# A change to a kernel

A Trainium2 kernel in Tile. Each change is traced through the code before it is run; then its result is given, and at the end why.

## The inputs

From the reference program:

~~~python
D_MODEL = 1024
BATCH = 1
SEQ = 2048
DEPTH = 1
ATTN_HEADS = 4
ATTN_HEAD_DIM = 64
ATTN_V_DIM = 2 * ATTN_HEAD_DIM
ATTN_WIDTH = ATTN_HEADS * ATTN_V_DIM
QK_COLS = ATTN_HEADS * 2 * ATTN_HEAD_DIM
Q_BLOCK = 128
CONV_CHANNELS = D_MODEL // 2
CONV_WIDTH = 31
N_BRANCHES = 2
IN_COLS = 2 * QK_COLS + ATTN_WIDTH + 2 * CONV_CHANNELS + N_BRANCHES * D_MODEL
N_GROUPS = 4
EXPERTS_PER_GROUP = 8
N_EXPERTS = N_GROUPS * EXPERTS_PER_GROUP
EXPERT_FF = D_MODEL // 2
TOP_K = 2
MOE_BLOCK = 128
PLE_DIM = 256
EPS = 1e-6
kernel_name = "hybrid_diffattn_conformer_hmoe_block"
~~~

The reference program's inputs, by name, type and shape:

~~~text
x: float32 [1, 2048, 1024]
p: float32 [1, 1, 2048, 256]
norm_mix: float32 [1, 1024]
w_in: float32 [1, 1024, 4608]
b_conv_in: float32 [1, 1024]
b_gate: float32 [1, 2048]
q_norm: float32 [1, 2, 64]
k_norm: float32 [1, 2, 64]
lambda_q1: float32 [1, 64]
lambda_k1: float32 [1, 64]
lambda_q2: float32 [1, 64]
lambda_k2: float32 [1, 64]
subln: float32 [1, 128]
w_attn_out: float32 [1, 512, 1024]
conv_w: float32 [1, 31, 512]
conv_b: float32 [1, 512]
conv_ln_g: float32 [1, 512]
conv_ln_b: float32 [1, 512]
w_conv_out: float32 [1, 512, 1024]
b_conv_out: float32 [1, 1024]
w_o: float32 [1, 1024, 1024]
norm_ffn: float32 [1, 1024]
w_router_group: float32 [1, 1024, 4]
b_router_group: float32 [1, 4]
w_router_expert: float32 [1, 1024, 32]
b_router_expert: float32 [1, 32]
w1: float32 [1, 32, 1024, 512]
w3: float32 [1, 32, 1024, 512]
w2: float32 [1, 32, 512, 1024]
norm_ple: float32 [1, 1024]
w_ple_gate: float32 [1, 1024, 1024]
b_ple_gate: float32 [1, 1024]
w_ple_proj: float32 [1, 256, 1024]
~~~

## The kernel

This version passes the check below. Parts that the changes do not touch are left out, as marked.

~~~python
import math
from contextlib import ExitStack
import numpy as np
import concourse.bass as bass
import concourse.tile as tile
from concourse import mybir
F32 = mybir.dt.float32
F32R = mybir.dt.float32r
BF16 = mybir.dt.bfloat16
I32 = mybir.dt.int32
AF = mybir.ActivationFunctionType
ALU = mybir.AluOpType
AX = mybir.AxisListType
PSUM = bass.MemoryType.PSUM
DRAM = bass.MemoryType.DRAM
P = 128
S = 2048
D = 1024
NT = S // P
NK = D // P
H = 4
HD = 64
C = 512
CW = 31
EPS = 1e-6
LAM_INIT = 0.8 - 0.6 * math.exp(0.0)
NE = 32
NG = 4
EPG = 8
FF = 512
HALF = 1024
# ... lines 32 to 38 stand in the diff
MERGE_W = (2, 5)
AHEAD = 6
# ... lines 41 to 48 stand in the diff
AT_ENG = "scalar"
LATE_FIRST = 0
LEAD = (2, 200)
PV = {}
_o = 0
for _n, _w in (
    ("g_mix", 8), ("b_ca", 4), ("b_cg", 4), ("b_gate", 16), ("qg", 1), ("kg", 1), ("subln", 1),
    ("conv_w", 4 * CW), ("conv_b", 4), ("ln_g", 4), ("ln_b", 4), ("b_co", 8), ("g_ffn", 8),
):
    PV[_n] = (_o, _o + _w)
    _o += _w
NPV = _o
def f32(ap):
# ... lines 62 to 67 stand in the diff
        self.stop = stop
    def split(self, hi, lo, x, lo_eng=None):
        nc = self.nc
        nc.scalar.activation(hi, x, AF.Copy)
        (lo_eng or nc.vector).tensor_tensor(lo, x, f32(hi), ALU.subtract)
    def mm3(self, ps, lh, ll, rh, rl, start, stop):
        nc = self.nc
        nc.tensor.matmul(ps, lh, rh, start=start, stop=False)
        nc.tensor.matmul(ps, lh, rl, start=False, stop=False)
        nc.tensor.matmul(ps, ll, rh, start=False, stop=stop)
# ... lines 78 to 80 left out
    def build(self):
        tc, nc = self.tc, self.nc
        with ExitStack() as ctx:
            cp = ctx.enter_context(tc.tile_pool(name="const", bufs=1, reuse_waits="tile"))
            self.dr = ctx.enter_context(tc.tile_pool(name="scratch", bufs=1, space=DRAM, reuse_waits="tile"))
            self.consts(cp)
# ... lines 87 to 91 left out
            self.V = dr.tile([H, P, NT, 2, P], F32R, name="V")
            self.G = dr.tile([16, P, S], F32, name="G")
            self.AT = dr.tile([4, P, S], F32, name="AT")
            self.HD = dr.tile([S, D], F32, name="HD")
            self.T = dr.tile([S + PADS, D], F32, name="T")
            self.PJ = dr.tile([S // 2, D], F32, name="PJ")
            self.Y = dr.tile([2 * (S + PADS), D], F32, name="Y")
            self.ctx = ctx
            self.CT = dr.tile([4, P, S], F32, name="CT")
            with ExitStack() as uctx:
                self.up = uctx.enter_context(tc.tile_pool(name="u", bufs=1, reuse_waits="tile"))
                self.mix()
                self.attn()
            for st in ("keep", "merge", "moe", "ple"):
                if self.stop == st:
                    break
# ... lines 108 to 121 stand in the diff
        self.pvt = cp.tile([P, NPV], F32, name="pvt")
        nc.sync.dma_start(self.pvt, A["pv"])
        self.bc = cp.tile([P, 36 + 4 * HD], F32, name="bc")
        nc.sync.dma_start(self.bc, A["bc"])
        self.tokm = cp.tile([P, 2 * NT + 1], F32, name="tokm")
        nc.sync.dma_start(self.tokm, A["tokm"])
        cst = cp.tile([P, 4, P], F32, name="cst")
        nc.sync.dma_start(cst, A["cst"])
        self.ident = cst[:, 0, :]
        self.maskb = cp.tile([P, P], BF16, name="maskb")
        nc.vector.tensor_copy(self.maskb, cst[:, 1, :])
        self.identb = cp.tile([P, P], BF16, name="identb")
        nc.vector.tensor_copy(self.identb, cst[:, 0, :])
# ... lines 135 to 140 stand in the diff
        self.neglam = cp.tile([P, 1], F32, name="neglam")
        self.s0 = cp.tile([P, H, NT], F32, name="s0")
        self.ones1 = cp.tile([P, 1], F32, name="ones1")
        nc.vector.memset(self.ones1, 1.0)
        self.eps = cp.tile([P, 1], F32, name="eps")
        nc.vector.memset(self.eps, EPS)
        self.qg8 = cp.tile([P, 1], F32, name="qg8")
        nc.vector.tensor_scalar_mul(self.qg8, self.pv("qg"), 1.0 / math.sqrt(HD))
        self.zero = cst[:, 1, :]
        nc.vector.memset(self.zero, 0.0)
    def rstd(self, pool, ss, shape, n, tag, bufs=None):
        nc = self.nc
        std = pool.tile(shape, F32, name=tag + "_std", tag=tag + "_std", bufs=bufs)
        nc.scalar.activation(std, ss, AF.Sqrt, bias=self.eps, scale=1.0 / n)
        nc.vector.reciprocal(std, std)
        return std
    def mix(self):
        tc, nc, A = self.tc, self.nc, self.A
        with ExitStack() as ctx:
            sp = ctx.enter_context(tc.tile_pool(name="sp", bufs=2, reuse_waits="tile"))
            cvp = ctx.enter_context(tc.tile_pool(name="cv", bufs=1, reuse_waits="tile"))
            wp = ctx.enter_context(tc.tile_pool(name="w", bufs=4, reuse_waits="tile"))
            px = ctx.enter_context(tc.tile_pool(name="px", bufs=4, space=PSUM, reuse_waits="tile"))
# ... lines 164 to 168 left out
            def gate_weights(j):
                tiles = [wp.tile([P, 4, 384], dt, name=n, tag=n, bufs=b) for n, dt, b in (("wraw", F32, 2), ("wh", F32R, 4), ("wl", F32R, 4))]
                return self.gate_weights(j, [t.rearrange("p a b -> p (a b)")[:, :1024] for t in tiles])
            def weights(src, cols):
                hs, ls = [], []
                for q in range(2):
                    raw = wp.tile([P, 4, 384], F32, name="wraw", tag="wraw", bufs=2)[:, :, :cols]
                    nc.sync.dma_start(raw, src[q])
                    wh = wp.tile([P, 4, 384], F32R, name="wh", tag="wh")[:, :, :cols]
                    wl = wp.tile([P, 4, 384], F32R, name="wl", tag="wl")[:, :, :cols]
                    self.split(wh, wl, raw)
                    hs += [wh[:, i, :] for i in range(4)]
                    ls += [wl[:, i, :] for i in range(4)]
                return hs, ls
            steps = [("u", 0, 0), ("u", 0, 1)]
            for hf in range(2):
                steps += [("conv", hf, j, (0, 1)) for j in range(4)]
                ng = 16 - hf * GATES_LATE
                gates = [("gate", hf, j, (0, 1)) for j in range(ng)]
                if hf == 0:
                    last = [[("gate", hf, j, (n,)) for j in range(ng - 3, ng)] for n in range(2)]
# ... lines 190 to 193 left out
                for h in range(H):
                    steps += [("head", hf, h, (0, 1))] + gates[: per[h]]
                    gates = gates[per[h] :]
            held = {}
            def fetch(st):
                kind, hf, j, _ = st
# ... lines 200 to 207 left out
            for i, st in enumerate(steps):
# ... lines 209 to 213 left out
                kind, hf, j, ns = st
                t0 = hf * HALF
# ... lines 216 to 237 left out
    def lam(self):
        nc, sp = self.nc, self.sp
        pr = sp.tile([P, 2, HD], F32, name="lampr", tag="sq")
# ... lines 241 to 254 left out
        for _, f in due:
# ... lines 256 to 263 left out
    def mix_u(self, t0, n):
        nc, A, sp, px = self.nc, self.A, self.sp, self.px
# ... lines 266 to 268 left out
        for t in range(4):
            xt = sp.tile([P, D], F32, name="xt", tag="qk")
# ... lines 271 to 273 left out
        R = px.tile([P, 512], F32, name="R", tag="px")
# ... lines 275 to 285 left out
        ps = self.pp.tile([P, 512], F32, name="ps", tag="ps")
# ... lines 287 to 292 left out
        nc, sp = self.nc, self.sp
# ... lines 294 to 317 left out
    def gate_weights(self, j, tiles, lo_eng=None):
        raw, wh, wl = tiles
# ... lines 320 to 322 left out
    def mix_gate(self, j, t0, w, u, ns=(0, 1)):
        nc, sp = self.nc, self.sp
# ... lines 325 to 331 left out
        nc, sp, px = self.nc, self.sp, self.px
        (wh, wl), (uh, ul) = w, u
# ... lines 334 to 338 left out
                ps = self.pp.tile([P, 512], F32, name="ps", tag="ps")[:, :384]
# ... lines 340 to 361 left out
    def mix_qk(self, h, qn, c0):
        nc, sp, px = self.nc, self.sp, self.px
# ... lines 364 to 369 left out
        for ps, gain, DH, DL in ((tq, self.qg8, self.QH, self.QL), (tk, self.pv("kg"), self.KH, self.KL)):
            hi = sp.tile([P, 512], F32R, name="qhi", tag="qhi")
            lo = sp.tile([P, 512], F32R, name="qlo", tag="qlo")
# ... lines 373 to 376 left out
    def mix_ln(self, co, t0, n):
        nc, gp, px = self.nc, self.gp, self.px
        c = [co[:, j, n * 512 : (n + 1) * 512] for j in range(4)]
        def total(parts):
            acc = gp.tile([P, 512], F32, name="lnacc", tag="lnacc", bufs=2)
            nc.gpsimd.tensor_tensor(acc, parts(0), parts(1), ALU.add)
            for j in (2, 3):
                nc.gpsimd.tensor_tensor(acc, acc, parts(j), ALU.add)
            return acc
# ... lines 386 to 404 left out
        sums = total(lambda j: c[j])
        self.after(LN_AFTER[0] + n * 5, centre)
    def attn(self):
        tc, nc = self.tc, self.nc
        with ExitStack() as ctx:
            kp = ctx.enter_context(tc.tile_pool(name="kv", bufs=2, reuse_waits="tile"))
            sp = ctx.enter_context(tc.tile_pool(name="asp", bufs=2, reuse_waits="tile"))
# ... lines 412 to 417 left out
            def late_weights(j):
                if j < 16:
                    tiles = [kp.tile([P, 1024], dt, name=n, tag=n, bufs=b) for n, dt, b in (("graw", F32, 2), ("gh", F32R, 3), ("gl", F32R, 3))]
                    late[j] = self.gate_weights(j, tiles, getattr(nc, GATE_LO))
            groups = [(h, g) for h in range(H) for g in range(NT // 2)]
            def probs(h, g):
                if g == 0:
                    self.Kt = []
                    for m in range(2):
                        ms = slice(m * HD, (m + 1) * HD)
                        kt = kp.tile([P, S], F32R, name="Kt", tag="K")
                        for cs in (slice(0, 512), slice(512, S)):
                            nc.sync.dma_start(f32(kt[:HD, cs]), f32(self.KH[h, ms, cs]))
                            nc.sync.dma_start(f32(kt[HD:, cs]), f32(self.KL[h, ms, cs]))
                        self.Kt.append(kt)
                Qt = kp.tile([P, 4, 256], F32R, name="Qt", tag="Q")
                for l, src in enumerate((self.QH, self.QL)):
                    v = f32(src[h, :, g * 256 : (g + 1) * 256]).rearrange("(m d) s -> d m s", m=2)
# ... lines 436 to 438 left out
                if g == 0:
                    self.Vt = kp.tile([P, NT, 2, P], F32R, name="Vt", tag="V", bufs=1)
                    nc.sync.dma_start(f32(self.Vt), f32(self.V[h]))
                return h, g, self.attn_probs(h, g, Qt, self.Kt), self.Vt
            for n, hg in enumerate(groups):
                with ExitStack() as lead:
                    if n < LEAD[0]:
                        lead.enter_context(tc.high_priority(LEAD[1]))
                    pr = probs(*hg)
# ... lines 448 to 455 left out
                last = pr
# ... lines 457 to 461 left out
    def attn_probs(self, h, g, Qt, Kt):
        nc, sp = self.nc, self.asp
        nch = (2 * g + 4) // 4
        nm = sp.tile([P, 2, 2, 4], F32, name="nm", tag="nm")
        sums = sp.tile([P, 2, 2, 4], F32, name="sums", tag="sums")
        top = sp.tile([P, 2, 2], F32, name="top", tag="top")
        common = [True, nch <= COMMON]
        prs = []
        for qi in range(2):
# ... lines 471 to 483 stand in the diff
                    last = c == nch - 1
                    sc = self.pS.tile([P, 512], F32, name="sc", tag="sc")
                    scs.append(sc)
                    ks = Kt[m][:, c * 512 : c * 512 + n]
                    nc.tensor.matmul(sc[:, :n], Qt[:, 2 * m, qs], ks, start=True, stop=False)
                    nc.tensor.matmul(sc[:, :n], Qt[:, 2 * m + 1, qs], ks, start=False, stop=not last)
                    if last:
                        nc.tensor.matmul(sc[:, w - P : w], self.identb, self.maskb, start=False, stop=True)
                    nc.vector.tensor_reduce(nm[:, qi, m, c : c + 1], sc[:, :w], AX.X, ALU.max, negate=True)
                    if not common[m]:
                        exps([c], nm[:, qi, m, c : c + 1])
                if common[m]:
                    t = nm[:, qi, m, 0:1]
                    if nch > 1:
                        t = top[:, qi, m : m + 1]
                        nc.vector.tensor_reduce(t, nm[:, qi, m, :nch], AX.X, ALU.min)
                    exps(range(nch), t)
            prs.append(list(zip(pr, ws)))
# ... lines 502 to 504 left out
        if not common[1]:
            a, fv = nm[:, :, 1, :nch], s[:, :, :nch]
            nc.vector.tensor_reduce(top[:, :, 1], a, AX.X, ALU.min)
            nc.vector.tensor_tensor(fv, top[:, :, 1:2].to_broadcast([P, 2, nch]), a, ALU.subtract)
            nc.scalar.activation(fv, fv, AF.Exp)
            nc.vector.tensor_tensor(sums[:, :, 1, :nch], fv, sums[:, :, 1, :nch], ALU.mult)
        if nch > 1:
            nc.vector.tensor_reduce(tot, sums[:, :, :, :nch], AX.X, ALU.add)
        else:
            tot = sums[:, :, :, 0]
        nc.vector.reciprocal(self.s0[:, h, 2 * g : 2 * g + 2], tot[:, :, 0])
        nc.vector.reciprocal(rat, tot[:, :, 1])
        nc.vector.scalar_tensor_tensor(rat, rat, self.neglam, tot[:, :, 0], ALU.mult, ALU.mult)
        if not common[1]:
            nc.vector.tensor_tensor(fv, fv, rat.unsqueeze(2).to_broadcast([P, 2, nch]), ALU.mult)
# ... lines 520 to 526 stand in the diff
    def attn_out(self, h, g, prs, Vt):
        nc, sp = self.nc, self.asp
        po = self.pO.tile([P, 512], F32, name="po", tag="po")
        out = po[:, :256]
        for b in range(g + 1):
            tp = self.pT.tile([P, 2, 256], F32, name="tp", tag="tp")
# ... lines 533 to 539 stand in the diff
            self.split(ah, al, tp)
            for j in range(2):
                kt = 2 * b + j
                self.mm3(out, Vt[:, kt, 0, :], Vt[:, kt, 1, :], ah[:, j, :], al[:, j, :], kt == 0, kt == 2 * g + 1)
        o = sp.tile([P, 256], F32, name="o", tag="o")
        nc.scalar.copy(o, out)
# ... lines 546 to 548 left out
        for qi in range(2):
            nc.tensor.matmul(po[:, 256 + qi : 257 + qi], sq[:, qi * P : (qi + 1) * P], self.ones1, start=True, stop=True)
        nc.vector.tensor_copy(self.st[:, h, 2 * g : 2 * g + 2], po[:, 256:258])
    def merge(self):
        tc, nc, A = self.tc, self.nc, self.A
        with ExitStack() as ctx:
            self.wp = ctx.enter_context(tc.tile_pool(name="mw", bufs=MERGE_W[1], reuse_waits="tile"))
            self.raws = MERGE_W[0]
            mp = ctx.enter_context(tc.tile_pool(name="mm", bufs=1, reuse_waits="tile"))
            sp = ctx.enter_context(tc.tile_pool(name="msp", bufs=2, reuse_waits="tile"))
            pp = ctx.enter_context(tc.tile_pool(name="mpp", bufs=3, space=PSUM, reuse_waits="tile"))
            px = ctx.enter_context(tc.tile_pool(name="mpx", bufs=2, space=PSUM, reuse_waits="tile"))
            pr = ctx.enter_context(tc.tile_pool(name="mpr", bufs=1, space=PSUM, reuse_waits="tile"))
            self.mp, self.sp, self.pp, self.px, self.pr = mp, sp, pp, px, pr
            self.gffn = mp.tile([P, D], F32, name="gffn")
            nc.sync.dma_start(self.gffn, A["g_ffn"])
            self.wr = mp.tile([P, NK, 36], F32, name="wr")
            nc.sync.dma_start(self.wr, A["wr"])
            g = self.pv("g_ffn", 0, NK).unsqueeze(2).to_broadcast([P, NK, 36])
            nc.vector.tensor_tensor(self.wr, self.wr, g, ALU.mult)
            self.rc = mp.tile([P, NBLK * NE + P + 2 * NE], F32, name="rc")
            nc.sync.dma_start(self.rc, A["rc"])
            self.tab = pr.tile([P, NBLK * NE], F32, name="tab")
            for k in range(NK):
                nc.sync.dma_start(self.T[S:, k * P : (k + 1) * P], self.zero[:PADS, :])
            units = [A["wac"][j] for j in range(NK)] + [A["wo"][i] for i in range(NK)]
            units, ready = units * 4 + halves(A["wpp"]) + halves(A["pT"][0]), []
# ... lines 576 to 586 left out
            r = self.rstd(mp, self.st, [P, H, NT], P, "sub")
            nc.vector.tensor_tensor(r, r, self.s0, ALU.mult)
            def branch(src, q, tag):
                hi = mp.tile([P, 2048], F32R, name=tag + "h", tag=tag + "h").rearrange("p (j c) -> p j c", j=4)
                lo = mp.tile([P, 2048], F32R, name=tag + "l", tag=tag + "l").rearrange("p (j c) -> p j c", j=4)
                for j in range(4):
                    raw = sp.tile([P, 512], F32, name="braw", tag="braw", bufs=3)
                    nc.sync.dma_start(raw, src[j, :, q * 512 : (q + 1) * 512])
                    if tag == "ba":
                        R = px.tile([P, 512], F32, name="aR", tag="tps")
                        for i in range(4):
                            t = q * 4 + i
                            nc.tensor.matmul(
                                R[:, i * P : (i + 1) * P], r[:, j, t : t + 1].to_broadcast([P, P]), self.ident, start=i == 0, stop=i == 3
                            )
                        nc.vector.scalar_tensor_tensor(raw, raw, sub8, R, ALU.mult, ALU.mult)
# ... lines 603 to 610 left out
            for q in range(4):
# ... lines 612 to 615 left out
                for j in range(NK):
# ... lines 617 to 624 left out
                    wh, wl = (x.rearrange("p (m k c) -> p m k c", m=2, k=4) for x in ready.pop(0))
                    nc.scalar.activation(ga, ga, AF.Sigmoid)
                    y = []
                    for m in range(2):
                        ps = pp.tile([P, 512], F32, name="mps", tag="mps")
                        for k in range(4):
                            self.mm3(ps, wh[:, m, k, :], wl[:, m, k, :], br[m][0][:, k, :], br[m][1][:, k, :], k == 0, k == 3)
                        y.append(ps)
                    nc.vector.tensor_tensor(ga[:, 0, :], y[0], ga[:, 0, :], ALU.mult)
                    nc.vector.scalar_tensor_tensor(ga[:, 1, :], y[1], self.pv("b_co", j), ga[:, 1, :], ALU.add, ALU.mult)
                    nc.vector.tensor_tensor(ga[:, 0, :], ga[:, 0, :], ga[:, 1, :], ALU.add)
                    self.split(mh[:, j, :], ml[:, j, :], ga[:, 0, :])
                    ga = nga
                if q < 3:
                    bq = [branch(self.AT, q + 1, "ba"), branch(self.CT, q + 1, "bc")]
                for cc in range(4):
                    fetch()
                    fetch()
                    w = [tuple(x.rearrange("p (k c) -> p k c", k=4) for x in ready.pop(0)) for _ in range(2)]
                    for t in range(4):
                        ps = pp.tile([P, 512], F32, name="mps", tag="mps")[:, :256]
                        ts = slice(t * P, (t + 1) * P)
                        for k in range(NK):
                            wh, wl = w[k // 4]
                            self.mm3(ps, mh[:, k, ts], ml[:, k, ts], wh[:, k % 4, :], wl[:, k % 4, :], k == 0, k == NK - 1)
                        hs = hq[:, t, cc * 256 : (cc + 1) * 256]
                        nc.vector.tensor_tensor(hs, ps, hs, ALU.add)
                        junk = sp.tile([P, 256], F32, name="junk", tag="junk")
                        nc.scalar.activation(junk, hs, AF.Square, accum_out=ss[:, t, cc : cc + 1])
# ... lines 654 to 659 left out
            for _ in range(4):
                fetch()
            self.pick()
            self.first = [self.gather(self.idx[:, b * NE : b * NE + 1]) for b in range(2)]
# ... lines 664 to 671 left out
    def logits(self, cc, t, hq, lp):
        nc, sp = self.nc, self.sp
        ps = self.px.tile([P, 512], F32, name="tps", tag="tps")
        for i in range(4):
            k = cc * 2 + i % 2
            nc.tensor.transpose(ps[:, i * P : (i + 1) * P], hq[:, t + i // 2, k * P : (k + 1) * P], self.ident)
        hT = sp.tile([P, 512], F32, name="hT", tag="hT")
        nc.scalar.copy(hT, ps)
        def products():
            for i in range(4):
                k = cc * 2 + i % 2
                first, last = cc == 0 and t == 0 and i == 0, cc == 3 and t == 2 and i == 3
                nc.tensor.matmul(lp[:, t + i // 2, :], hT[:, i * P : (i + 1) * P], self.wr[:, k, :], start=first, stop=last)
        self.todo.append([1, products])
    def merge_tail(self, q, hq, ss, lp):
        nc, sp = self.nc, self.sp
# ... lines 688 to 694 stand in the diff
            a = q * 512 + t * P
            tt = sp.tile([P, D], F32, name="tt", tag="tt")
            nc.scalar.activation(tt, hq[:, t, :], AF.Copy, scale=r[:, t : t + 1])
# ... lines 698 to 705 stand in the diff
        def new(*shape, dt=F32):
            nonlocal n
            n += 1
            return sp.tile([P, *shape], dt, name=f"r{n}", tag=f"r{n}", bufs=1)
        def bc(ap, shape, axis):
            return ap.unsqueeze(axis).to_broadcast([P, *shape])
        def first(vals, top, k):
            c, o, i = new(4, k), new(4, k), new(4)
            V.tensor_tensor(c, vals, bc(top, (4, k), 2), ALU.is_equal)
            io = bc(self.iota[:, :k], (4, k), 1)
            V.scalar_tensor_tensor(c, c, -64.0, io, ALU.mult, ALU.add)
# ... lines 717 to 727 stand in the diff
        V.tensor_reduce(m1, ev, AX.X, ALU.max)
        o1 = first(ev, m1, EPG)
        V.scalar_tensor_tensor(ev2, o1, -1e30, ev, ALU.mult, ALU.add)
        V.tensor_reduce(m2, ev2, AX.X, ALU.max)
        o2 = first(ev2, m2, EPG)
        E = []
        for o in (o1, o2):
            e = new(4, NG, EPG)
            V.tensor_tensor(e, bc(og, (4, NG, EPG), 3), bc(o, (4, NG, EPG), 2), ALU.mult)
            E.append(e.rearrange("p t g e -> p t (g e)"))
        Sb = new(4, NE, dt=BF16)
        V.tensor_tensor(Sb, E[0], E[1], ALU.add)
        pre = self.pr.tile([P, 5, NE], F32, name="pre", tag="pre")
        for t in range(4):
            nc.tensor.matmul(pre[:, t + 1 :, :], self.onesb, bc(Sb[:, t, :], (4 - t, NE), 1), start=t == 0, stop=False)
# ... lines 743 to 745 left out
        V.tensor_tensor(code, pre[:, :4, :], bc(self.base, (4, NE), 1), ALU.add)
        V.tensor_tensor(self.base, pre[:, 4, :], self.base, ALU.add)
        V.scalar_tensor_tensor(code, code, float(NE), bc(self.iota[:, :NE], (4, NE), 1), ALU.mult, ALU.add)
        ck = new(4, 2)
        for k in range(2):
            tmp = new(4, NE)
            V.tensor_tensor(tmp, E[k], code, ALU.mult)
            V.tensor_reduce(ck[:, :, k], tmp, AX.X, ALU.add)
# ... lines 754 to 758 left out
        V.tensor_tensor(bi, bi, ci, ALU.add)
        V.tensor_copy(mf, mi)
        V.tensor_copy(bf, bi)
        for t in range(4):
            for k in range(2):
# ... lines 764 to 766 left out
                ob = sp.tile([P, NBLK * NE], F32R, name="ob", tag="ob")
                V.tensor_scalar(ob, self.rc[:, : NBLK * NE], bf[:, t, k : k + 1], self.tokm[:, i : i + 1], ALU.is_equal, ALU.mult)
                nc.tensor.matmul(self.tab, oh, ob, start=i == 0, stop=i == 2 * NT - 1)
    def pick(self):
        nc, sp = self.nc, self.sp
        V = nc.vector
        N = NBLK * NE
# ... lines 774 to 780 left out
        V.tensor_tensor(tmp, self.base, own32, ALU.mult)
        V.tensor_reduce(vals[:, 1:2], tmp, AX.X, ALU.add)
        row, mine, rank, slot, half = new("row", NE), new("mine", 1), new("rank", 1), new("slot", 1), new("half", 1)
        V.scalar_tensor_tensor(row, self.base, -float(NE), self.iota[:, :NE], ALU.mult, ALU.add)
        V.memset(row[:, :1], -1e6)
        V.tensor_tensor(tmp, row, own32, ALU.mult)
        V.tensor_reduce(mine, tmp, AX.X, ALU.add)
        V.tensor_scalar(tmp, row, mine, None, ALU.is_lt)
        V.tensor_reduce(rank, tmp, AX.X, ALU.add)
# ... lines 790 to 802 left out
        for g in range(4):
            nc.tensor.transpose(tp[:, g * P : (g + 1) * P], tab[:, g * P : (g + 1) * P], self.ident)
        turned = sp.tile([P, N], F32, name="turned", tag="hT")
        V.tensor_copy(turned, tp)
        dp = self.px.tile([P, N], F32, name="dps", tag="tps")
        for g in range(4):
            nc.tensor.matmul(dp[:, g * P : (g + 1) * P], turned[:, g * P : (g + 1) * P], bd.rearrange("p j s -> p (j s)"), start=g == 0, stop=g == 3)
        free = sp.tile([P, N], F32, name="free", tag="hT")
        V.tensor_scalar(free, dp, 0.0, self.tokm[:, 2 * NT :], ALU.is_ge, ALU.mult)
        V.scalar_tensor_tensor(self.dst, dp, 2.0 * S, free, ALU.add, ALU.add)
        V.tensor_single_scalar(self.idx, self.dst, 1, ALU.arith_shift_right)
        vp = self.pr.tile([P, 5, NE], F32, name="vp", tag="pre")
# ... lines 815 to 817 left out
    def projected(self, t, pt, w, pool, tag, o):
        for n in range(2):
            ps = pool.tile([P, 512], F32, name="pps", tag=tag)
            for k in range(2):
                a = t % 4 * 256 + k * P
                (ph, pl), (wh, wl) = pt[t % 8 // 4], w[k]
                ks, ns = slice(a, a + P), slice(n * 512, (n + 1) * 512)
                self.mm3(ps, ph[:, ks], pl[:, ks], wh[:, ns], wl[:, ns], k == 0, k == 1)
            self.nc.scalar.copy(o[:, n * 512 : (n + 1) * 512], ps)
    def project(self, parts):
        for t, tag in zip(range(0, 8, 2), ("bch", "bcl") * 2):
            o = self.mp.tile([P, 2, D], F32, name="pj", tag=tag)
# ... lines 830 to 832 left out
    def moe(self):
# ... lines 834 to 836 left out
        self.wp = ctx.enter_context(tc.tile_pool(name="ew", bufs=MOE_W[1], reuse_waits="tile"))
        self.raws = MOE_W[0]
        self.ep = ctx.enter_context(tc.tile_pool(name="ep", bufs=2, reuse_waits="tile"))
        self.eu = ctx.enter_context(tc.tile_pool(name="eu", bufs=2, space=PSUM, reuse_waits="tile"))
        self.et = ctx.enter_context(tc.tile_pool(name="et", bufs=2, space=PSUM, reuse_waits="tile"))
        self.ed = ctx.enter_context(tc.tile_pool(name="ed", bufs=2, space=PSUM, reuse_waits="tile"))
        engines = [ET.PE, ET.Activation, ET.DVE, ET.Pool, ET.SP]
        col = lambda t, e, b: t[:, b * NE + e : b * NE + e + 1]
        val = lambda i, e, lo, hi, eng=engines: nc.values_load(self.slots[0:1, i, e : e + 1], engines=eng, min_val=lo, max_val=hi)
        def rows(e, b):
            return self.gather(col(self.idx, e, b)) if e < NE else None
        W, src = {}, []
        self.last = W
        def pull(n, after=None):
            for _ in range(n):
                i = sum(len(w) for w in W.values())
                e, c = i // 12, i % 12
                if e > NE:
                    return
                if c == 0:
                    W[e] = []
                    if e == NE:
                        src[:] = halves(A["wpp"]) + halves(A["pT"][1]) + [A["wpg"][c, i] for c in range(2) for i in range(4)]
                    elif e:
                        i = val(0, e, 0, NE - 1, [ET.SP])
                        src[:] = [A["we"][bass.ds(i, 1), c] for c in range(12)]
# ... lines 863 to 868 stand in the diff
        pull(12 - EARLY, self.gathered)
        xs0 = rows(1, 0)
# ... lines 871 to 899 stand in the diff
        c = self.ep.tile([P, 1], I32, name=tag, tag=tag)
        self.nc.gpsimd.tensor_copy(c, t[:, bass.ds(b, 1)])
        return c
    def unit(self, src, lo_eng=None, after=None):
        nc = self.nc
        raw = self.wp.tile([P, 1024], F32, name="eraw", tag="eraw", bufs=self.raws)
        load = nc.sync.dma_start(raw, src)
        if after:
            self.tc.add_manual_dep(load.ins, after.ins.name, mybir.DependencyInfo(mybir.DependencyClass.Sync, mybir.DependencyReason.DATA))
        wh = self.wp.tile([P, 1024], F32R, name="ewh", tag="ewh")
        wl = self.wp.tile([P, 1024], F32R, name="ewl", tag="ewl")
        self.split(wh, wl, raw, lo_eng)
        return wh, wl
    def gather(self, idx, xs=None):
        if xs is None:
            xs = self.xp.tile([P, D], F32, name="xs", tag="xs")
        self.gathered = self.nc.gpsimd.indirect_dma_start(
# ... lines 917 to 1002 stand in the diff
        V.scalar_tensor_tensor(self.wt[:, :, 1], e2, 1.0, den, ALU.add, ALU.mult)
        V.reciprocal(self.wt[:, :, 0], self.wt[:, :, 1])
        V.tensor_tensor(self.wt[:, :, 1], e2, self.wt[:, :, 0], ALU.mult)
    def ple(self):
        nc, A, ep = self.nc, self.A, self.ep
        w = self.last[NE]
        wpp, pt, wg = w[:2], w[2:4], (w[4:8], w[8:])
        big = lambda name, tag, **k: self.wp.tile([P, D], F32, name=name, tag=tag, **k)
# ... lines 1011 to 1014 left out
        order = [*range(8, NT), *range(8)]
        pj, h2, xt = {}, {}, {}
        def projection(i):
            if i >= NT:
# ... lines 1019 to 1023 left out
            else:
                self.projected(t, pt, wpp, self.ed, "ed", pj[t])
        def combined(i):
            if i >= NT:
# ... lines 1028 to 1032 left out
            for k in range(2):
                ys = big("ys", "ewl")
                nc.sync.dma_start(ys, self.Y[:, :].rearrange("(s k) d -> s k d", k=2)[a : a + P, k, :])
                nc.vector.scalar_tensor_tensor(h, ys, self.wt[:, t, k : k + 1], h, ALU.mult, ALU.add)
            hn = ep.tile([P, D], F32, name="hn", tag="y")
            ss = ep.tile([P, 1], F32, name="pss", tag="pss")
            nc.scalar.activation(hn, h, AF.Square, accum_out=ss)
            r = self.rstd(ep, ss, [P, 1], D, "p")
            nc.vector.scalar_tensor_tensor(hn, h, r, gb[0], ALU.mult, ALU.mult)
            xt[t] = self.turned(hn, more=i % 2 == 1)
        for i in range(AHEAD):
# ... lines 1044 to 1056 stand in the diff
                if c == 0:
                    combined(i + 1)
            projection(i + AHEAD)
            nc.vector.tensor_tensor(sg, sg, pj[t], ALU.mult)
            nc.gpsimd.tensor_tensor(sg, sg, h2[t], ALU.add)
            nc.scalar.dma_start(self.out[t * P : (t + 1) * P, :], sg)
def layout(inputs):
# ... lines 1064 to 1077 left out
    cst = np.stack([
# ... lines 1079 to 1083 left out
    we, wc = a["w_attn_out"].reshape(4, P, NK, P), a["w_conv_out"].reshape(4, P, NK, P)
    w13 = np.stack([a["w1"], a["w3"]], 1).reshape(NE, 2, 4, 2, P, 2, 256)
    out = {
        "tokm": np.concatenate([
            (np.arange(2 * S, dtype=np.float32) - 2 * S).reshape(NT, P, 2).transpose(1, 0, 2).reshape(P, -1), i[:, None],
        ], 1),
        "wac": np.stack([we, wc]).transpose(3, 2, 0, 1, 4).reshape(NK, P, 1024),
        "wo": a["w_o"].reshape(2, 4, P, 4, 256).transpose(3, 0, 2, 1, 4).reshape(NK, P, 1024),
        "g_ffn": bcast(a["norm_ffn"]),
        "wr": np.concatenate([a["w_router_group"], a["w_router_expert"]], 1).reshape(NK, P, 36).transpose(1, 0, 2),
        "we": np.concatenate([
            w13.transpose(0, 5, 2, 4, 3, 1, 6).reshape(NE, 8, P, 1024), a["w2"].reshape(NE, 4, P, D),
        ], 1),
        "wpg": a["w_ple_gate"].reshape(4, 2, P, 2, 512).transpose(3, 0, 2, 1, 4).reshape(2, 4, P, 1024),
        "wpp": a["w_ple_proj"].reshape(2, P, D).transpose(1, 0, 2).reshape(P, 2 * D),
        "gbple": np.stack([bcast(a["norm_ple"]), bcast(a["b_ple_gate"])]),
        "pT": a["p"][0].reshape(2, 8, P, 2, P).transpose(0, 4, 1, 3, 2).reshape(2, P, 2048),
        "rc": np.concatenate([
            np.broadcast_to(np.arange(NBLK * NE), (P, NBLK * NE)), np.kron(np.eye(4), np.ones((NE, NE))),
            np.tile(np.eye(NE), (4, 1)), np.broadcast_to(i[:, None] % NE, (P, NE)),
        ], 1).astype(np.float32),
        "bc": bcast(a["b_router_group"], a["b_router_expert"], a["lambda_q1"], a["lambda_k1"], a["lambda_q2"], a["lambda_k2"]),
        "x": x, "xT": f(x.T), "pv": f(pv), "cst": f(cst),
        "wqkv": np.stack([cols((h * P, P), (512 + h * P, P), (1024 + h * P, P)) for h in range(H)]),
        "wc": np.stack([cols((1536 + j * P, P), (2048 + j * P, P)) for j in range(4)]),
        "wg": a["w_in"][:, 2560:].reshape(NK, P, 16, P).transpose(2, 1, 0, 3).reshape(16, P, D),
    }
    return {k: f(v) for k, v in out.items()}
def body(tc, A, out, stop=None):
# ... lines 1113 to 1115 left out
def kernel(**inputs):
# ... lines 1117 to 1120 left out
    A = {k[3:]: nc.dram_tensor(k, v.shape, mybir.dt.from_np(v.dtype), kind="ExternalInput").ap() for k, v in arrays.items()}
# ... lines 1122 to 1126 left out
~~~

## The check

Each version is built for the chip and then run in the instruction-level simulator with its race detector on. The run must end, and the outputs must be finite and agree with the reference within bounds. A version can fail by a data race, a semaphore race, a deadlock, NaN or inf, wrong values, a read of memory that it has not written, or a refusal by the build. The simulator fills memory that was never written with NaN and refuses most reads of bytes that still belong to an earlier tile. Tile gives a tile its slot at its first write; tiles of one tag take their slots in the order in which the code first writes them, while other ready work may be reordered; a deadlock over slots is found when the kernel is built.

## Change 1, to the kernel above

~~~diff
--- before.py
+++ after.py
@@ -32,7 +32,7 @@
 HT = HALF // P
 NBLK = S // P
 GATES_LATE = 12
-PR_BUFS = 11
+PR_BUFS = (13, 9)
 QK_AFTER = 10
 LN_AFTER = (4, 9)
 LOGITS_AFTER = 2
@@ -41,8 +41,10 @@
 EARLY = 4
 MOE_W = (9, 15)
 POOL_UNITS = (2, 6, 10)
-PULLS = (2, 1, 0, 3, 2, 2, 2)
+PULLS = (3, 2, 2, 1, 2, 2)
 PADS = 64
+FEW = 64
+HALF_FEW = 6
 ATTN_PSUM = (4, 1, 2, 1)
 COMMON = 1
 GATE_LO = "gpsimd"
@@ -62,6 +64,8 @@
     return ap.bitcast(F32)
 def halves(x):
     return [x[:, :1024], x[:, 1024:]]
+def AGAIN(nc, out, ps, sb):
+    nc.scalar.activation(out, ps, AF.Copy)
 class K:
     def __init__(self, tc, A, out, stop=None):
         self.tc, self.nc, self.A, self.out = tc, tc.nc, A, out
@@ -108,14 +112,11 @@
                 getattr(self, st)()
     def keep(self):
         cp = self.ctx.enter_context(self.tc.tile_pool(name="keep", bufs=1, reuse_waits="tile"))
-        self.L = cp.tile([P, NT, NG + NE], F32, name="L")
-        self.base = cp.tile([P, NE], F32, name="base")
+        self.gl = cp.tile([P, NT, NG], F32, name="gl")
         self.nc.vector.memset(self.base, 0.0)
-        self.wt = cp.tile([P, NT, 2], F32, name="wt")
         self.dst = cp.tile([P, NBLK * NE], I32, name="dst")
         self.idx = cp.tile([P, NBLK * NE], I32, name="idx")
         self.slots = cp.tile([1, 3, NE], I32, name="slots")
-        self.tops = cp.tile([P, 3, NT], F32, name="tops")
         self.xp = self.ctx.enter_context(self.tc.tile_pool(name="xp", bufs=2, reuse_waits="tile"))
     def consts(self, cp):
         nc, A = self.nc, self.A
@@ -135,6 +136,9 @@
         self.trib = cp.tile([P, P], BF16, name="trib")
         nc.vector.tensor_copy(self.trib, cst[:, 2, :])
         self.iota = cst[:, 3, :]
+        self.base, self.wt, self.tops = (cst[:, 2, a:b] for a, b in ((0, NE), (NE, 2 * NE), (2 * NE, 2 * NE + 3 * NT)))
+        self.wt = self.wt.rearrange("p (t k) -> p t k", k=2)
+        self.tops = self.tops.rearrange("p (k t) -> p k t", k=3)
         self.onesb = cp.tile([P, P], BF16, name="onesb")
         nc.vector.memset(self.onesb, 1.0)
         self.st = cp.tile([P, H, NT], F32, name="st")
@@ -471,13 +475,13 @@
             i = 2 * g + qi
             qs = slice(qi * P, (qi + 1) * P)
             ws = [min(4, i + 1 - 4 * c) * P for c in range(nch)]
-            pr = [sp.tile([P, 2, 512], F32, name="pr", tag="pr", bufs=PR_BUFS) for _ in ws]
+            pr = [[sp.tile([P, 512], F32, name=f"pr{m}", tag=f"pr{m}", bufs=PR_BUFS[m]) for m in range(2)] for _ in ws]
             for m in range(2):
                 scs = []
                 def exps(cs, top):
                     for c in cs:
                         nc.scalar.activation(
-                            pr[c][:, m, : ws[c]], scs[c][:, : ws[c]], AF.Exp, bias=top, accum_out=sums[:, qi, m, c : c + 1]
+                            pr[c][m][:, : ws[c]], scs[c][:, : ws[c]], AF.Exp, bias=top, accum_out=sums[:, qi, m, c : c + 1]
                         )
                 for c, w in enumerate(ws):
                     n = max(w, 256)
@@ -520,7 +524,7 @@
         for qi in range(2):
             for c in range(nch):
                 pr, w = prs[qi][c]
-                p0, p1 = pr[:, 0, :w], pr[:, 1, :w]
+                p0, p1 = (x[:, :w] for x in pr)
                 r = rat[:, qi : qi + 1] if common[1] else s[:, qi, c : c + 1]
                 nc.vector.scalar_tensor_tensor(p0, p1, r, p0, ALU.mult, ALU.add)
         return prs
@@ -533,7 +537,7 @@
             for j in range(2):
                 for qi in range(2):
                     kt = 2 * b + j
-                    src = prs[qi][kt // 4][0][:, 0, kt % 4 * P : (kt % 4 + 1) * P] if kt <= 2 * g + qi else self.zero
+                    src = prs[qi][kt // 4][0][0][:, kt % 4 * P : (kt % 4 + 1) * P] if kt <= 2 * g + qi else self.zero
                     nc.tensor.transpose(tp[:, j, qi * P : (qi + 1) * P], src, self.ident)
             ah = sp.tile([P, 2, 256], F32R, name="ah", tag="ah")
             al = sp.tile([P, 2, 256], F32R, name="al", tag="al")
@@ -688,7 +692,7 @@
         tot = sp.tile([P, 4], F32, name="htot", tag="htot")
         nc.vector.tensor_reduce(tot, ss, AX.X, ALU.add)
         r = self.rstd(sp, tot, [P, 4], D, "h")
-        L = self.L[:, q * 4 : q * 4 + 4, :]
+        L = sp.tile([P, 4, NG + NE], F32, name="L", tag="L", bufs=1)
         nc.vector.tensor_tensor(L, lp, r.unsqueeze(2).to_broadcast([P, 4, 36]), ALU.mult)
         nc.vector.tensor_tensor(L, L, self.bc[:, :36].unsqueeze(1).to_broadcast([P, 4, 36]), ALU.add)
         for t in range(4):
@@ -698,8 +702,8 @@
             nc.gpsimd.tensor_tensor(tt, tt, self.gffn, ALU.mult)
             nc.gpsimd.dma_start(self.T[a : a + P, :], tt)
         nc.gpsimd.dma_start(self.HD[q * 512 : (q + 1) * 512, :].rearrange("(t p) d -> p t d", p=P), hq)
-        self.route(q)
-    def route(self, q):
+        self.route(q, L)
+    def route(self, q, L):
         nc, sp = self.nc, self.sp
         V = nc.vector
         n = 0
@@ -717,11 +721,11 @@
             V.tensor_reduce(i, c, AX.X, ALU.min)
             V.tensor_tensor(o, c, bc(i, (4, k), 2), ALU.is_equal)
             return o
-        L = self.L[:, q * 4 : q * 4 + 4, :]
         gl, el = L[:, :, :NG], L[:, :, NG:].rearrange("p t (g e) -> p t g e", g=NG)
         gmax, m1, m2 = (self.tops[:, i, q * 4 : q * 4 + 4] for i in range(3))
         V.tensor_reduce(gmax, gl, AX.X, ALU.max)
         og = first(gl, gmax, NG)
+        V.tensor_tensor(self.gl[:, q * 4 : q * 4 + 4, :], gl, bc(gmax, (4, NG), 2), ALU.subtract)
         es, ev, ev2 = new(4, NG, EPG), new(4, EPG), new(4, EPG)
         V.tensor_tensor(es, el, bc(og, (4, NG, EPG), 3), ALU.mult)
         V.tensor_reduce(ev, es.rearrange("p t g e -> p t e g"), AX.X, ALU.add)
@@ -863,6 +867,17 @@
                     else:
                         src[:] = [A["we"][0, c] for c in range(12)]
                 W[e].append(self.unit(src[c], nc.gpsimd if c in POOL_UNITS else nc.vector, after))
+        def many(e, w, n, xt, fill):
+            self.block(w, xt, col(self.dst, e, 1), fill)
+            with tc.If(n > 2 * P):
+                g = self.ep.tile([P, D], F32, name="g", tag="y")
+                self.gather(col(self.idx, e, 2), g)
+                self.block(w, self.turned(g, True, xt[3]), col(self.dst, e, 2), y=g)
+                with tc.If(n > 3 * P):
+                    with tc.For_i(3, val(2, e, 0, NBLK), 1) as i:
+                        b = i * NE + e
+                        self.gather(self.column(self.idx, b, "ix"), g)
+                        self.block(w, self.turned(g, True, xt[3]), self.column(self.dst, b, "dx"), y=g)
         self.ctx.enter_context(tc.manual_schedule(engines={ET.SP}))
         xt, xt1 = (self.turned(x, more=i == 1) for i, x in enumerate(self.first))
         pull(EARLY)
@@ -871,29 +886,36 @@
         with tc.manual_schedule(engines=set(engines)):
             for e in range(NE):
                 w = W[e]
-                ps = self.raised(w, xt, 0, "eu")
+                h0 = self.gated(self.raised(w, xt, 0, self.ups("eu")))
+                u1, t0 = self.ups("eu"), self.halves()
+                fill = lambda: self.raised(w, xt, 1, u1, lambda: self.turn(h0, t0))
+                pull(PULLS[0])
                 n = val(1, e, 0, S)
-                with tc.If(n > P):
-                    if e:
-                        xt1 = self.turned(rows(e, 1) if e % 2 else xs1, more=True)
-                    self.block(w, xt1, col(self.dst, e, 1))
-                    with tc.If(n > 2 * P):
-                        g = self.ep.tile([P, D], F32, name="g", tag="y")
-                        self.gather(col(self.idx, e, 2), g)
-                        self.block(w, self.turned(g, xt1), col(self.dst, e, 2), y=g)
-                        with tc.If(n > 3 * P):
-                            with tc.For_i(3, val(2, e, 0, NBLK), 1) as i:
-                                b = i * NE + e
-                                self.gather(self.column(self.idx, b, "ix"), g)
-                                self.block(w, self.turned(g, xt1), self.column(self.dst, b, "dx"), y=g)
+                with tc.If(n > P) as more:
+                    if e % 2:
+                        xt1 = self.turned(rows(e, 1), more=True)
+                    with tc.If(n > P + FEW) as full:
+                        many(e, w, n, xt1, fill)
+                    with full.Else():
+                        self.block(w, xt1, col(self.dst, e, 1), fill, few=True)
+                with more.Else():
+                    fill()
                 if e % 2:
                     xs1 = rows(e + 1, 1)
-                def turn_next():
-                    nonlocal xs0, xt
-                    if e + 1 < NE:
-                        xt = self.turned(xs0)
-                    xs0 = rows(e + 2, 0)
-                self.block(w, xt, col(self.dst, e, 0), ps, pull, turn_next)
+                h1 = self.gated(u1)
+                pull(PULLS[1])
+                yd = self.yds()
+                self.down(w, yd, 0, 0, t0)
+                t1 = self.turn(h1, self.halves())
+                pull(PULLS[2])
+                self.down(w, yd, 0, 1, t0)
+                if e + 1 < NE:
+                    xt = self.turned(xs0)
+                xs0 = rows(e + 2, 0)
+                pull(PULLS[3])
+                if e % 2 and e + 1 < NE:
+                    xt1 = self.turned(xs1, more=True)
+                self.lowered(w, yd, t1, col(self.dst, e, 0), pull=lambda n: pull(PULLS[4 + n]))
                 if e == 0:
                     pull(MOE_W[1] - 12)
     def column(self, t, b, tag):
@@ -917,86 +939,113 @@
             out=xs, out_offset=None, in_=self.T[:, :], in_offset=bass.IndirectOffsetOnAxis(ap=idx, axis=0)
         )
         return xs
-    def turned(self, x, into=None, more=False):
+    def turned(self, x, more=False, into=None):
         nc = self.nc
         if into is None:
-            into = tuple(self.ep.tile([P, NK, P], F32R, name=n, tag=n + "m" * more, bufs=1) for n in ("xh", "xl"))
-        xh, xl = into
+            into = self.ep.tile([P, NK, 2 * P + FEW * more], F32R, name="xt", tag="xt" + "m" * more, bufs=1)
+        lo = into[:, :, P + FEW * more :]
         for g in range(2):
             ps = self.et.tile([P, 512], F32, name="tps", tag="et")
             for k in range(4):
                 c = g * 4 + k
                 nc.tensor.transpose(ps[:, k * P : (k + 1) * P], x[:, c * P : (c + 1) * P], self.ident)
             s = slice(g * 4, g * 4 + 4)
-            self.split(xh[:, s, :], xl[:, s, :], ps.rearrange("p (k c) -> p k c", k=4))
-        return xh, xl
-    def raised(self, w, xt, f, tag, half=lambda: None):
-        ps = self.eu.tile([P, 512], F32, name="ups", tag=tag)
-        wk = lambda k, i: w[4 * f + k // 2][i][:, k % 2 * 512 : (k % 2 + 1) * 512]
+            self.split(into[:, s, :P], lo[:, s, :], ps.rearrange("p (k c) -> p k c", k=4))
+            if more:
+                AGAIN(nc, into[:, s, P : P + FEW], ps.rearrange("p (k c) -> p k c", k=4)[:, :, :FEW], into[:, s, :FEW])
+        return into[:, :, :P], lo, into[:, :, P : 2 * P], into
+    def ups(self, tag):
+        return self.eu.tile([P, 512], F32, name="ups", tag=tag)
+    def yds(self):
+        return [self.ed.tile([P, 512], F32, name="yd", tag="ed") for _ in range(2)]
+    def halves(self):
+        return self.ep.tile([P, 4, P], F32R, name="hh", tag="hh")
+    def both(self, ps, x, w, start, stop):
+        if start:
+            self.nc.tensor.matmul(ps, x, w[0], start=True, stop=False)
+        self.nc.tensor.matmul(ps[:FEW], x[:, :FEW], w[1], start=False, stop=False)
+        if not start:
+            self.nc.tensor.matmul(ps, x, w[0], start=False, stop=stop)
+    def total(self, into, ps):
+        self.nc.scalar.copy(into, ps[FEW:])
+        self.nc.vector.tensor_tensor(into, into, ps[:FEW], ALU.add)
+    def raised(self, w, xt, f, ps, half=lambda: None, few=False):
+        wk = lambda k: [x[:, k % 2 * 512 : (k % 2 + 1) * 512] for x in w[4 * f + k // 2]]
         for g in range(2):
             ks = range(4 * g, 4 * g + 4)
             for k in ks:
-                self.nc.tensor.matmul(ps, xt[0][:, k, :], wk(k, 0), start=k == 0, stop=False)
-                self.nc.tensor.matmul(ps, xt[0][:, k, :], wk(k, 1), start=False, stop=False)
+                if few:
+                    self.both(ps, xt[2][:, k, :], wk(k), k == 0, k == NK - 1)
+                else:
+                    for i in range(2):
+                        self.nc.tensor.matmul(ps, xt[0][:, k, :], wk(k)[i], start=k + i == 0, stop=False)
+                if few and k == HALF_FEW:
+                    half()
             for k in ks:
-                self.nc.tensor.matmul(ps, xt[1][:, k, :], wk(k, 0), start=False, stop=k == NK - 1)
-            if g == 0:
+                if not few:
+                    self.nc.tensor.matmul(ps, xt[1][:, k, :], wk(k)[0], start=False, stop=k == NK - 1)
+            if g == 0 and not few:
                 half()
         return ps
-    def block(self, w, xt, dst, ps=None, pull=lambda n: None, turn_next=lambda: None, y=None):
-        nc, ep = self.nc, self.ep
-        tag = "ev" if ps is None else "eu"
-        def gated(ps):
-            hd = ep.tile([P, 256], F32, name="hd", tag="hd")
-            nc.scalar.activation(hd, ps[:, :256], AF.Silu)
-            nc.vector.tensor_tensor(hd, hd, ps[:, 256:], ALU.mult)
-            return hd
-        def turn(hd):
-            ps = self.et.tile([P, 512], F32, name="hps", tag="et")[:, :256]
-            for k in range(2):
-                nc.tensor.transpose(ps[:, k * P : (k + 1) * P], hd[:, k * P : (k + 1) * P], self.ident)
-            hh = ep.tile([P, 256], F32R, name="hh", tag="hh")
-            hl = ep.tile([P, 256], F32R, name="hl", tag="hl")
-            self.split(hh, hl, ps)
-            return hh, hl
-        def down(f, n, ht):
-            for k in range(2):
-                wh, wl = w[8 + 2 * f + k]
-                ks, ns = slice(k * P, (k + 1) * P), slice(n * 512, (n + 1) * 512)
-                self.mm3(yd[n], ht[0][:, ks], ht[1][:, ks], wh[:, ns], wl[:, ns], f == 0 and k == 0, f == 1 and k == 1)
-        h0 = gated(self.raised(w, xt, 0, tag) if ps is None else ps)
-        pull(PULLS[0])
-        def half():
-            nonlocal t0
-            t0 = turn(h0)
-            pull(PULLS[1])
-        t0 = None
-        u = self.raised(w, xt, 1, tag, half)
-        h1 = gated(u)
-        pull(PULLS[2])
-        yd = [self.ed.tile([P, 512], F32, name="yd", tag="ed") for _ in range(2)]
-        down(0, 0, t0)
-        t1 = turn(h1)
-        pull(PULLS[3])
-        down(0, 1, t0)
-        turn_next()
-        pull(PULLS[4])
+    def gated(self, ps, t=None):
+        nc, hd, R = self.nc, self.ep.tile([P, 256], F32, name="hd", tag="hd", bufs=3), slice(0, P)
+        if t is not None:
+            self.total(t, ps)
+            ps, R = t, slice(0, FEW)
+        nc.scalar.activation(hd[R], ps[:, :256], AF.Silu)
+        nc.vector.tensor_tensor(hd[R], hd[R], ps[:, 256:], ALU.mult)
+        return hd
+    def turn(self, hd, ht, few=False):
+        n = FEW if few else P
+        ps = self.et.tile([P, 512], F32, name="hps", tag="et")[:, : 2 * n]
+        for k in range(2):
+            self.nc.tensor.transpose(ps[:, k * n : (k + 1) * n], hd[:n, k * P : (k + 1) * P], self.ident[:n, :n])
+        hi, lo = (ht[:, :2, :FEW], ht[:, :2, FEW:]) if few else (ht[:, :2], ht[:, 2:])
+        self.split(hi, lo, ps.rearrange("p (k c) -> p k c", k=2))
+        return ht
+    def down(self, w, yd, f, n, ht, few=False):
+        for k in range(2):
+            wk = [x[:, n * 512 : (n + 1) * 512] for x in w[8 + 2 * f + k]]
+            start, stop = f == 0 and k == 0, f == 1 and k == 1
+            if few:
+                self.both(yd[n], ht[:, k, :], wk, start, stop)
+            else:
+                self.mm3(yd[n], ht[:, k, :], ht[:, 2 + k, :], *wk, start, stop)
+    def lowered(self, w, yd, ht, dst, y=None, pull=lambda n: None, few=False):
+        nc = self.nc
         if y is None:
-            y = ep.tile([P, D], F32, name="y", tag="y")
+            y = self.ep.tile([P, D], F32, name="y", tag="y")
+        R = slice(0, FEW if few else P)
         for n in range(2):
-            down(1, n, t1)
-            nc.scalar.copy(y[:, n * 512 : (n + 1) * 512], yd[n])
-            pull(PULLS[5 + n])
+            self.down(w, yd, 1, n, ht, few)
+            yn = y[R, n * 512 : (n + 1) * 512]
+            if few:
+                self.total(yn, yd[n])
+            else:
+                nc.scalar.copy(yn, yd[n])
+            pull(n)
         nc.gpsimd.indirect_dma_start(
-            out=self.Y[:, :], out_offset=bass.IndirectOffsetOnAxis(ap=dst, axis=0), in_=y, in_offset=None
+            out=self.Y[:, :], out_offset=bass.IndirectOffsetOnAxis(ap=dst[R], axis=0), in_=y[R], in_offset=None
         )
+    def block(self, w, xt, dst, fill=lambda: None, y=None, few=False):
+        if few:
+            y = self.ep.tile([P, D], F32, name="y", tag="y")
+        part = lambda f: y[:FEW, f * 512 : (f + 1) * 512] if few else None
+        t0, t1 = self.halves(), None
+        h0 = self.gated(self.raised(w, xt, 0, self.ups("ev"), few=few), part(0))
+        h1 = self.gated(self.raised(w, xt, 1, self.ups("ev"), lambda: self.turn(h0, t0, few), few), part(1))
+        yd = self.yds()
+        self.down(w, yd, 0, 0, t0, few)
+        self.down(w, yd, 0, 1, t0, few)
+        fill()
+        self.lowered(w, yd, self.turn(h1, self.halves(), few), dst, y, few=few)
     def weights(self):
         nc = self.nc
         V = nc.vector
-        e = self.ep.tile([P, NT, NG + 1], F32, name="we", tag="hd")
+        e = self.ep.tile([P, NT, NG + 1], F32, name="we", tag="hd", bufs=3)
         den, e2 = self.ep.tile([P, NT], F32, name="den", tag="den", bufs=1), e[:, :, NG]
-        gmax, m1, m2 = (self.tops[:, i, :] for i in range(3))
-        V.tensor_tensor(e[:, :, :NG], self.L[:, :, :NG], gmax.unsqueeze(2).to_broadcast([P, NT, NG]), ALU.subtract)
+        m1, m2 = (self.tops[:, i, :] for i in range(1, 3))
+        V.tensor_copy(e[:, :, :NG], self.gl)
         V.tensor_tensor(e2, m2, m1, ALU.subtract)
         nc.scalar.activation(e, e, AF.Exp)
         V.tensor_reduce(den, e[:, :, :NG], AX.X, ALU.add)
@@ -1044,13 +1093,13 @@
             projection(i)
         combined(0)
         for i, t in enumerate(order):
-            xh, xl = xt[t]
+            x = xt[t]
             sg = self.xp.tile([P, D], F32, name="psg", tag="xs")
             for c in range(2):
                 ps = self.eu.tile([P, 512], F32, name="gps", tag="eu")
                 for k in range(NK):
                     wh, wl = (x[:, k % 2 * 512 : (k % 2 + 1) * 512] for x in wg[c][k // 2])
-                    self.mm3(ps, xh[:, k, :], xl[:, k, :], wh, wl, k == 0, k == NK - 1)
+                    self.mm3(ps, x[0][:, k, :], x[1][:, k, :], wh, wl, k == 0, k == NK - 1)
                 cs = slice(c * 512, (c + 1) * 512)
                 nc.vector.tensor_tensor(sg[:, cs], ps, gb[1][:, cs], ALU.add)
                 nc.scalar.activation(sg[:, cs], sg[:, cs], AF.Sigmoid)
~~~

### Trace

1. Hunks in order.
 - Constants: `PR_BUFS` becomes (13, 9), `PULLS` becomes (3, 2, 2, 1, 2, 2), and `FEW` = 64, `HALF_FEW` = 6, `AGAIN` are new.
 - `keep`/`consts`: `L` goes, `gl` arrives, and `base`, `wt`, `tops` become views of `cst[:, 2, :]`.
 - `attn_probs`/`attn_out`: tile `pr` splits into tags `pr0`, `pr1`.
 - `merge_tail`/`route`: `L` is a local tile, `gl` keeps group logit minus maximum.
 - `moe`: `many`, a restructured expert loop, `fill` inside the branches, `pull(PULLS[0])` above the `If`.
 - `turned`, `ups`, `yds`, `halves`, `both`, `total`, `raised`, `gated`, `turn`, `down`, `lowered`, `block`: operand packing in `xt` and `hh`, PSUM tags `eu`, `ev`, `et`, `ed`.
 - `weights`: reads `gl`; tag `hd` has 3 buffers.
 - `ple`: uses `x[0]`, `x[1]`.

2. Views of `cst[:, 2, :]`. The ranges are base 0:32, wt 32:64 and tops 64:112, inside 128 columns. `wt` is 16 x 2 = 32 and `tops` is 3 x 16 = 48. Is the triangle matrix lost? `nc.vector.tensor_copy(self.trib, cst[:, 2, :])` stands above the views, and `memset(self.base, 0.0)` comes later in `keep` on the same tile, so Tile tracks the WAR. The printed users read `trib`'s copy or `onesb`. The views hold.

3. `pr` tiles. At g = 7, nch = 4, so one group makes 8 `pr0` and 8 `pr1`. Slots are 13 and 9, so each covers a group, and the surplus is 5 and 1. For `pr1` the last read is the `scalar_tensor_tensor` in the same `attn_probs`, so its tiles free before the next group needs all 8. For `pr0` the reads are in `attn_out` of the previous group. With 8 held by group 7 and group 0 of the next head needing 2, 10 fit; for g = 6 to 7, 8 + 8 = 16 exceeds 13, but the old 11 paired slots also were below 16. Later tiles wait there for the preceding group's transposes. Whether those transposes are issued early enough depends on lines 448 to 455, which are left out; the count moved from 11 to 13, in the looser direction for `pr0`.

4. Local `L`. It is written by two `tensor_tensor` and read in `route`. The write `self.gl[:, q*4:q*4+4, :]` runs for q = 0 to 3, which covers all 16 rows before `weights`. The old form subtracted the same maximum later, so values match.

5. Packed `xt`. With `more`, the width is 320: hi at 0:128, the copy of hi's first 64 at 128:192, lo at 192:320. `xt[2]` is 128:256, which is hi64 followed by lo64. `AGAIN` writes 128:192 by the same ACT copy from PSUM as hi, for both g. Without `more`, the width is 256 and lo starts at 128. All bytes read are written.

6. Few-row products. `both` gives rows 0:64 = hi·wh + hi·wl, and rows 64:128 = lo·wh. At start the full matmul comes first with `start=True`, which sets the bits in all four quadrants; the 64-row matmul then adds. The last full matmul carries `stop`. `total` copies PSUM rows 64:128 into rows 0:64 and adds PSUM rows 0:64: one PSUM input to VectorE, as the Trainium skill (PSUM) allows. `turn` uses `hd[:64]`, `ident[:64, :64]` and output columns 0:64 and 64:128; `ht[:, k, :]` is again hi64, lo64. The scatter uses `dst[R]`, `y[R]` with 64 rows; the fill slots beyond are never needed for n at most 192, since block 1 then holds at most 64 rows. This path is consistent.

7. PSUM and `hh` slots in the new order. Tags eu, ev, et, ed hold 2 banks each, 8 together. `u1` gets its bank at its first write in `fill`, with the f = 0 bank beside it. For `hh`, two slots: in `block`, the block's `t0` is read by both `down(..., 0, ...)` calls before `fill()` writes the outer `t0`, and the block's t1 takes the freed slot. A later block in `many` needs only one slot at a time, because both f = 0 products precede `turn(h1)`. `hd` has three. No cycle here.

8. Weight slots. `unit` makes one `ewh` and one `ewl` tile per pull, each tag with `MOE_W[1]` = 15 slots. `pull(EARLY)` gives 4 and `pull(12 - EARLY, ...)` gives 8, so units 0..11 exist at e = 0. `PULLS` sums to 12, the same as the old seven numbers.
 - e = 0: `pull(PULLS[0])` makes units 12, 13, 14, into the three empty slots. After the `If`, 2 + 2 + 1 + 2 + 2 = 9 more reach unit 23. The last one needs unit 8 released, whose two `down(w, yd, 0, ...)` reads are done. Then `pull(MOE_W[1] - 12)` makes 24, 25, 26, reusing units 9, 10, 11 after `lowered`.
 - Start of e = 1: 27 units have been made. Units 12..26 fill all 15 slots: the 12 of expert 1 and 3 of expert 2.

9. Now e = 1, top of the loop. The order is `h0 = self.gated(self.raised(w, xt, 0, ...))`, then `pull(PULLS[0])` with 3, then `with tc.If(n > P)`. Unit 27 needs the slot of unit 12, which is `W[1][0]`. Have all readers of unit 12 been issued? The main `raised` for f = 0 has. But inside the `If`, `many` and the few branch both call `self.block(w, xt1, ...)`, whose `self.raised(w, xt, 0, self.ups("ev"), ...)` reads `w[4 * f + k // 2]`, that is w[0] to w[3], units 12..15. These reads stand after the pull in the code.

10. Could the pull's write be moved behind the block? The first write of `ewh` is `nc.scalar.activation(hi, x, AF.Copy)` in `split`, on ACT. The loop sits in `tc.manual_schedule(engines=set(engines))` with PE, Activation, DVE, Pool and SP, so ACT keeps code order. The release of unit 12 depends on all of its accessors, the ones in the `If` included. The block's `gated` needs ACT for Silu, behind unit 27's split, and ACT also takes part in the branch. The Trainium skill (PSUM) states ScalarE's queue is strict FIFO. So ACT waits for a release that comes only from instructions issued after it: a cycle.

11. Did the removed order avoid it? The old loop had `self.block(w, xt1, ...)` in the `If` first, and all the `PULLS` pulls sat in the final `block(..., pull, ...)`, the first after f = 0 `gated`. There unit 27 waited only on work already issued. At e = 0 the new order escapes because three slots are empty; at e = 1 none are. Every later expert repeats the full state.

12. Forecast: steps 2 to 7 show no fault in printed lines, with one attention schedule line unseen. The slot cycle at e = 1 is independent of data, as the branch is traced regardless of the counts, and is met when the build assigns slots, before any simulated value. A deadlock is expected.

Verdict before the run: it deadlocks (chance of passing: 5 in 100).

### Result

The version deadlocked.

~~~text
DeadlockException: Deadlock detected!
Tile hd_16802 (needed by I-16755, BassTileConditionalBlock from kernel.py::872) is waiting for a slot of tag 'hd' (without tag= or offset=, a tile's tag is its name) of pool 'ep' (bufs=3); only 1 of that tag's slots is held (by hd_16577), but this control-flow block can't start until as many are free as its body uses.
If the tiles on a line above must be live at the same time, raise bufs= for their tag or give some of them another tag.
  line 1172, in kernel: with tile.TileContext(nc) as tc:
~~~

## Trying a fix

The message: the conditional block at line 872, `tc.If(n > 2 * P)` in `many`, cannot reserve `hd` slots; one of three is held, by `hd_16577`, likely the outer `h0`. `fill` reads `h0` in three branches, so its release follows the last. Below line 872 two `block` calls make four `hd` tiles, so the reservation likely wants all three. Making `h0` above the `If`, with `fill` reading it in the branches, set this off. The outer `t0` on `hh` likewise spans that block. Both need tags of their own; more `bufs` might only enlarge the reservation. Steps 8 to 10 found a separate cycle: the retained `pull(MOE_W[1] - 12)` fills the three spare weight slots that `pull(PULLS[0])` above the `If` needs at e = 1. Dropping that prefill keeps the new pull order.

~~~diff
--- before.py
+++ after.py
@@ -887,6 +887,6 @@
             for e in range(NE):
                 w = W[e]
-                h0 = self.gated(self.raised(w, xt, 0, self.ups("eu")))
-                u1, t0 = self.ups("eu"), self.halves()
+                h0 = self.gated(self.raised(w, xt, 0, self.ups("eu")), tag="h0", bufs=1)
+                u1, t0 = self.ups("eu"), self.halves("t0")
                 fill = lambda: self.raised(w, xt, 1, u1, lambda: self.turn(h0, t0))
                 pull(PULLS[0])
@@ -917,6 +917,4 @@
                     xt1 = self.turned(xs1, more=True)
                 self.lowered(w, yd, t1, col(self.dst, e, 0), pull=lambda n: pull(PULLS[4 + n]))
-                if e == 0:
-                    pull(MOE_W[1] - 12)
     def column(self, t, b, tag):
         c = self.ep.tile([P, 1], I32, name=tag, tag=tag)
@@ -959,6 +957,6 @@
     def yds(self):
         return [self.ed.tile([P, 512], F32, name="yd", tag="ed") for _ in range(2)]
-    def halves(self):
-        return self.ep.tile([P, 4, P], F32R, name="hh", tag="hh")
+    def halves(self, tag="hh"):
+        return self.ep.tile([P, 4, P], F32R, name="hh", tag=tag, bufs=1)
     def both(self, ps, x, w, start, stop):
         if start:
@@ -988,6 +986,6 @@
                 half()
         return ps
-    def gated(self, ps, t=None):
-        nc, hd, R = self.nc, self.ep.tile([P, 256], F32, name="hd", tag="hd", bufs=3), slice(0, P)
+    def gated(self, ps, t=None, tag="hd", bufs=2):
+        nc, hd, R = self.nc, self.ep.tile([P, 256], F32, name="hd", tag=tag, bufs=bufs), slice(0, P)
         if t is not None:
             self.total(t, ps)
@@ -1043,5 +1041,5 @@
         nc = self.nc
         V = nc.vector
-        e = self.ep.tile([P, NT, NG + 1], F32, name="we", tag="hd", bufs=3)
+        e = self.ep.tile([P, NT, NG + 1], F32, name="we", tag="hd", bufs=2)
         den, e2 = self.ep.tile([P, NT], F32, name="den", tag="den", bufs=1), e[:, :, NG]
         m1, m2 = (self.tops[:, i, :] for i in range(1, 3))
~~~

No outer `h0` or `t0` then holds a slot that a nested block reserves. Slot totals stay at three `hd`-sized and two `hh`-sized tiles, so space does not grow. Each expert starts with 12 units and three empty slots; the 12 pulls then reuse only slots whose reads precede them. The risk is a single `hh` slot, which in `block` suffices because both f = 0 products precede the second write, or a further hidden reservation over another tag. Chance of passing: 77 in 100.

The patched version passed the check.

The run confirms that the three changes together pass; the patched version was not run on a chip. The separate tag of `h0` removes the fault that the message reports. The `t0` split and the dropped prefill were not tested alone, so the run does not show that `t0` needs a tag of its own or that the prefill had to go. Given up are the second `hh` slot within `block` and the early making of units 24 to 26. No other printed place needs mending.

## Why change 1 failed

The message states the deciding rule, here for a tag whose tiles the body itself first writes: a control-flow block can't start until as many slots of the tag are free as its body uses. The patched version passes with four `hd` tiles in that body on two slots, so the need appears to be capped at `bufs`. In the old loop the main `block` came after the `If`; of its intermediate results only the PSUM tile `ps` crossed it, so no `hd` or `hh` tile did.

On a chip. The build stops while the instructions are being ordered, so no program exists and nothing reaches a chip.

The trace in hindsight. The trace missed the reported fault: it blamed weight slots, while the message names tag `hd`. Step 7 should have decided it. Its "No cycle here." is false: the outer `h0` holds one of the three `hd` slots, and the two left are fewer than the conditional reserves. Its "A later block in `many` needs only one slot at a time", said of `hh`, misses that a conditional reserves slots for its whole body, while the outer `t0` holds one of the two. Steps 8 to 10 recount correctly: 12 + 12 + 3 = 27 units, 15 slots full at e = 1. The message does not report that cycle, and whether it alone would have stopped the build was not run, because the patch drops the prefill together with the tag change. Step 12's claim that steps 2 to 7 show no fault in printed lines is false for the same reason as step 7, and its deadlock forecast was right only in outcome. Step 3's doubt over left-out attention lines is settled for the check by the patched version, which passes with `PR_BUFS` and the attention code unchanged.

To carry over. When a tile that the body does not use stays held across a control-flow block in Tile, subtract the slots of its tag so held from `bufs`, and compare the rest with the tiles of that tag in the body, nested blocks included. The patched version indicates that this need is capped at `bufs`, so a body with at least `bufs` tiles of a tag likely needs every slot of it free of tiles that the body does not use, and such a tile held across the block should have a tag of its own.
